# A change to a kernel

A Trainium2 kernel in Tile for eight cores. Each change is traced through the code before it is run; then its result is given, and at the end why.

## The inputs

From the reference program:

~~~python
D_MODEL = 2048
BATCH = 1
SEQ = 512
DEPTH = 1
N_MIXERS = 4
D_FF = 4 * D_MODEL
EPS = 1e-6
NEG = -1e30
FORCE = 1e30
CONV_WIDTH = 31
NSA_HEADS = 16
NSA_HEAD_DIM = D_MODEL // NSA_HEADS
NSA_KV_GROUPS = 4
NSA_HPG = NSA_HEADS // NSA_KV_GROUPS
CMP_BLOCK = 32
CMP_STRIDE = 16
SEL_BLOCK = 64
SEL_TOPK = 16
WINDOW = 512
NSA_Q_CHUNK = 32
POOL_WINDOWS = (2, 4, 8, 16)
POOL_GROUPS = len(POOL_WINDOWS)
POOL_GROUP_DIM = D_MODEL // POOL_GROUPS
MLA_HEADS = 16
MLA_NOPE_DIM = 128
MLA_ROPE_DIM = 64
MLA_V_DIM = 128
MLA_Q_RANK = 512
MLA_KV_RANK = 256
ROPE_THETA = 10000.0
MLA_Q_CHUNK = 128
N_USES = tuple((DEPTH - m + N_MIXERS - 1) // N_MIXERS for m in range(N_MIXERS))
kernel_name = "hybrid_conv_nsa_pool_mla_trunk"
~~~

The reference program's inputs, by name, type and shape, before any split over the cores:

~~~text
x: bfloat16 [1, 512, 2048]
c: bfloat16 [1, 2048]
ada_w: bfloat16 [1, 2048, 12288]
ada_b: bfloat16 [1, 12288]
norm1_g: bfloat16 [1, 2048]
norm2_g: bfloat16 [1, 2048]
mlp_w1: bfloat16 [1, 2048, 8192]
mlp_w2: bfloat16 [1, 8192, 2048]
final_g: bfloat16 [2048]
conv_w_in: bfloat16 [1, 2048, 4096]
conv_b_in: bfloat16 [1, 4096]
conv_w_dw: bfloat16 [1, 31, 2048]
conv_b_dw: bfloat16 [1, 2048]
conv_ln_g: bfloat16 [1, 2048]
conv_ln_b: bfloat16 [1, 2048]
conv_w_out: bfloat16 [1, 2048, 2048]
conv_b_out: bfloat16 [1, 2048]
nsa_w_q: bfloat16 [0, 2048, 2048]
nsa_w_kv_cmp: bfloat16 [0, 2048, 1024]
nsa_w_kv_slc: bfloat16 [0, 2048, 1024]
nsa_w_kv_win: bfloat16 [0, 2048, 1024]
nsa_cmp_pe: bfloat16 [0, 2, 32, 128]
nsa_cmp_w1: bfloat16 [0, 2, 32, 128, 128]
nsa_cmp_w2: bfloat16 [0, 2, 128, 128]
nsa_w_gate: bfloat16 [0, 2048, 48]
nsa_b_gate: bfloat16 [0, 48]
nsa_w_o: bfloat16 [0, 2048, 2048]
pool_w: bfloat16 [0, 4, 512, 512]
pool_b: bfloat16 [0, 2048]
pool_scale: bfloat16 [0, 2048]
mla_w_dq: bfloat16 [0, 2048, 512]
mla_q_norm_g: bfloat16 [0, 512]
mla_w_uq: bfloat16 [0, 512, 3072]
mla_w_dkv: bfloat16 [0, 2048, 320]
mla_kv_norm_g: bfloat16 [0, 256]
mla_w_uk: bfloat16 [0, 256, 2048]
mla_w_uv: bfloat16 [0, 256, 2048]
mla_w_o: bfloat16 [0, 2048, 2048]
~~~

## The kernel

This version passes the check below. Lines that stand in the diff are not repeated here, as marked.

~~~python
# ... lines 1 to 4 stand in the diff
CORES = ("core_a", "core_b", "hbm")
BF = mybir.dt.bfloat16
F32 = mybir.dt.float32
# ... lines 8 to 13 stand in the diff
EPS = 1e-6
XW = 32 + T + 4
def input_shard_spec():
    s = {}
    s["c"] = (None, CORES)
    s["ada_w"] = (None, CORES, None)
    s["norm2_g"] = (None, CORES)
    s["mlp_w1"] = (None, None, CORES)
    s["mlp_w2"] = (None, CORES, None)
    s["final_g"] = (CORES,)
    s["conv_w_dw"] = (None, None, CORES)
    s["conv_b_dw"] = (None, CORES)
    s["conv_ln_g"] = (None, CORES)
    s["conv_ln_b"] = (None, CORES)
    s["conv_w_out"] = (None, None, CORES)
# ... lines 29 to 35 stand in the diff
    for j in range(4):
        for m in range(8):
            k = 30 - 4 * m - j
            if k >= 0:
                t[k, 160 + j * 8 + m] = 0.5
    return t
def kernel(tc, ins, outs):
    nc = tc.nc
    out = outs[0]
    x = ins["x"][0]
    sp, act, pool, dve, pe = nc.sync, nc.scalar, nc.gpsimd, nc.vector, nc.tensor
    from contextlib import ExitStack
    es = ExitStack()
    with es:
        sb = es.enter_context(tc.sbuf_pool(name="sb", bufs=1))
# ... lines 51 to 57 stand in the diff
                    mybir.DependencyClass.Sync, mybir.DependencyReason.DATA), reason="order of the DMA queues")
        r_ada = sb.tile([128, 2, 8, 16], F32, name="r_ada")
        r_own = sb.tile([128, 8, 6], F32, name="r_own")
        r_g2 = sb.tile([128, 8, 2], F32, name="r_g2")
        r_ln = [sb.tile([128, 8, 4], F32, name=f"r_ln{c}") for c in range(NCH)]
        r_rms = [sb.tile([128, 8, 2], F32, name=f"r_rms{c}") for c in range(NCH)]
        r_vy = [sb.tile([128, 8, 2 * TC], BF, name=f"r_vy{c}") for c in range(NCH)]
        r_zf = [sb.tile([128, 8, 520], BF, name=f"r_zf{c}") for c in range(NCH)]
        shared = [r_ada[:], r_own[:], r_g2[:]] + [t[:] for g in (r_ln, r_rms, r_vy, r_zf) for t in g]
        cc = es.enter_context(tc.collective(replica_groups=[list(range(8))], shared_outs=shared, sems=25))
        sems = iter(cc.sems)
        def gather(dst, src):
            sem = next(sems)
            n = cc.remote_dma_broadcast_einops(dst, src, remote_sem=sem, repeat="R p f -> S p R f")
            cc.wait_inc(sem, n, acquire=[dst])
        def alltoall(dst, src):
            sem = next(sems)
            n = cc.remote_dma_broadcast_einops(dst, src, remote_sem=sem, rearrange="R p S f -> S p R f")
# ... lines 76 to 160 stand in the diff
            t = wk.tile([128, 16], F32, name="s_ada")
            done = dve.tensor_copy(t[:], pm[:])
            gather(r_ada[:, slot, :, :], t[:])
            return done
# ... lines 165 to 212 stand in the diff
            s1 = sb.tile([128, 16], BF, name="s1")
            dve.tensor_copy(s1[:], sh1[:])
            pc = pt.tile([128, 4], F32, name="pc", tag="sm")
            for h in range(2):
                for i in range(2):
                    for k in range(16):
                        pe.matmul(pc[:, 2 * h + i:2 * h + i + 1], win[:, k, h, i * 128:i * 128 + 128], s1[:, k:k + 1],
# ... lines 220 to 240 stand in the diff
            sq = wk.tile([128, 2, TC], BF, name="sq")
            for i in range(2):
                cp = pt.tile([128, TC], F32, name="cp", tag="tp")
                for m in range(8):
                    for g in range(4):
                        c0 = 32 + c * TC - 4 * m
# ... lines 247 to 254 stand in the diff
            for f, src in enumerate((u2s[c], sq)):
                for b in range(2):
                    for i in range(2):
                        pe.matmul(st[:, 2 * f + b:2 * f + b + 1], src[:, i, b * 128:(b + 1) * 128], ones[:],
                                  start=i == 0, stop=i == 1)
            ss = wk.tile([128, 4], F32, name="ss")
            dve.tensor_copy(ss[:], st[:])
            gather(r_ln[c][:], ss[:])
        def ln_rows(c):
            t = wk.tile([128, 4], F32, name="lnt")
            dve.tensor_reduce(t[:], r_ln[c][:].rearrange("p r f -> p f r"), axis=AX.X, op=OP.add)
            m2 = wk.tile([128, 2], F32, name="m2")
            dve.tensor_mul(m2[:], t[:, 0:2], t[:, 0:2])
            var = wk.tile([128, 2], F32, name="var")
            dve.scalar_tensor_tensor(var[:], t[:, 2:4], EPS, m2[:], OP.add, OP.subtract)
# ... lines 270 to 281 stand in the diff
                dve.tensor_mul(t1[:], u2s[c][:, i, :], bc[:, 0, :])
                t2 = wk.tile([128, TC], F32, name="t2", tag="t2")
                dve.tensor_sub(t2[:], t1[:], bc[:, 1, :])
                act.activation(vsend[c][:, i, :], t2[:], AF.Silu, bias=v2[:, 10 + i:11 + i], scale=v2[:, 8 + i:9 + i])
                gather(rv[:, :, i, :], vsend[c][:, i, :])
        own = sb.tile([128, 8], F32, name="own")
        a2 = sb.tile([128, 2], F32, name="a2")
        gb = sb.tile([128, 2], F32, name="gb")
        g2d = sb.tile([128, 2, 128], BF, name="g2d")
        zsend = [sb.tile([128, 2 * (TC + 1)], BF, name=f"zsend{c}") for c in range(NCH)]
        x1b = sb.tile([128, 2, T], BF, name="x1b")
        def own_mods(secs, dst):
# ... lines 294 to 300 stand in the diff
        def own_vectors():
            p2 = pt.tile([128, 64], BF, name="p2", tag="sm")
            pe.transpose(p2[:, 0:22], vec2[:], cst[0:22, 0:22])
            dve.tensor_copy(v2[:], p2[:, 0:22])
        def own_x():
            for i in range(2):
                pp = pt.tile([128, 4, 128], BF, name="ppo", tag="tp")
                for q in range(4):
                    pe.transpose(pp[:, q, :], xo[:, q, i * 128:(i + 1) * 128], ident)
                act.copy(xoT[:, i, :], pp[:].rearrange("p q t -> p (q t)"))
        def own_mods_use():
            o = own[:, 0:6]
            dve.tensor_reduce(o, r_own[:].rearrange("p r f -> p f r"), axis=AX.X, op=OP.add)
            dve.tensor_add(o, o, v2[:, 14:20])
            dve.scalar_tensor_tensor(a2[:], own[:, 4:6], 1.0, v2[:, 0:2], OP.add, OP.mult)
            dve.tensor_mul(gb[:], own[:, 0:2], v2[:, 12:14])
            for i in range(2):
                dve.tensor_copy(zsend[0][:, i * (TC + 1) + TC:i * (TC + 1) + TC + 1], own[:, 2 + i:3 + i])
                dve.tensor_scalar_add(xoT[:, i, :], xoT[:, i, :], gb[:, i:i + 1])
        def g2_use():
            o = own[:, 6:8]
            dve.tensor_reduce(o, r_g2[:].rearrange("p r f -> p f r"), axis=AX.X, op=OP.add)
            dve.tensor_add(o, o, v2[:, 20:22])
            for i in range(2):
                dve.tensor_scalar_mul(g2d[:, i, :], ident, own[:, 6 + i:7 + i])
        def w_out(c):
            W = TC + 1 if c == 0 else TC
# ... lines 328 to 346 stand in the diff
                for i in range(2):
                    pe.matmul(st[:, b:b + 1], sq[:, i, b * 128:(b + 1) * 128], ones[:], start=i == 0, stop=i == 1)
            ss = wk.tile([128, 2], F32, name="ss2")
            dve.tensor_copy(ss[:], st[:])
            gather(r_rms[c][:], ss[:])
        def rms_rows(c):
            t = wk.tile([128, 2], F32, name="rmt")
            dve.tensor_reduce(t[:], r_rms[c][:].rearrange("p r f -> p f r"), axis=AX.X, op=OP.add)
# ... lines 355 to 367 stand in the diff
                dve.tensor_mul(t1[:], acc[:, 0:TC], rb[:])
# ... lines 369 to 391 stand in the diff
            c, o = t0 // TC, t0 % TC
            return r_vy[c][:, :, 2 * o:2 * o + 2 * n]
        def f_view(q):
            t0, n = GR[q]
            c, b = t0 // TC, (t0 % TC) // 128
            return r_zf[c][:, :, b * 258:b * 258 + 258 * (n // 128)]
        ysend = {}
        w2 = []
        def mlp2(q, part):
            t0, n = GR[q]
            if part == 0:
                ysend[q] = sb.tile([128, 8, 2, n], BF, name=f"ysend{q}", tag=("X", "win", "ys2")[q])
            i = part
            for s in range(8):
                d = 2 * s + i
                acc = ps.tile([128, n], F32, name="acc2", tag="mm")
                for k in range(8):
                    pe.matmul(acc[:], w2[d // 8][:, k, (d % 8) * 128:(d % 8) * 128 + 128], hidb[:, k, t0:t0 + n],
                              start=k == 0, stop=k == 7)
                (dve.tensor_copy if s % 2 else act.copy)(ysend[q][:, s, i, :], acc[:])
            alltoall(y_view(q)[:, :, i * n:i * n + n], ysend[q][:, :, i, :])
        U16 = mybir.dt.uint16
        def reduce_out(q):
            t0, n = GR[q]
            nb = n // 128
            fs = wk.tile([128, 2, 258], BF, name="fs")
            yv = y_view(q).rearrange("p r (i t) -> p r i t", i=2)
            for b in range(nb):
                acc = ps.tile([128, 256], F32, name="accf", tag="mm")
                for i in range(2):
                    o = acc[:, i * 128:(i + 1) * 128]
                    pe.matmul(o, x1b[:, i, t0 + b * 128:t0 + b * 128 + 128], ident, start=True, stop=False)
                    for r in range(8):
                        pe.matmul(o, yv[:, r, i, b * 128:b * 128 + 128], g2d[:, i, :], start=False, stop=r == 7)
                junk = wk.tile([128, 256], BF, name="junk2")
                act.activation(junk[:], acc[:], AF.Square, accum_out=fs[:, b, 256:258].bitcast(F32))
                dve.tensor_mul(fs[:, b, 0:256], acc[:], fg[:])
            gather(f_view(q).bitcast(U16), fs[:, 0:nb, :].rearrange("p b f -> p (b f)").bitcast(U16))
        def store(q):
            t0, n = GR[q]
            for b in range(n // 128):
                v = f_view(q)[:, :, b * 258:b * 258 + 258]
                t = wk.tile([128, 1], F32, name="fst")
                stat = v[:, :, 256:258].bitcast(F32)
                dve.tensor_reduce(t[:], stat.rearrange("p r o -> p (o r)"), axis=AX.X, op=OP.add)
                dve.tensor_scalar(t[:], t[:], 1.0 / 2048, EPS, OP.mult, OP.add)
                rf = wk.tile([128, 1], F32, name="rf")
                pool.tensor_tensor(rf[:], t[:], mhalf[:, 0:1], OP.pow)
# ... lines 440 to 499 stand in the diff
        mlp2(1, 0)
        reduce_out(0)
        mlp2(1, 1)
        store(0)
        mlp2(2, 0)
        reduce_out(1)
        mlp2(2, 1)
        store(1)
        reduce_out(2)
        store(2)
~~~

## The check

Each version is built for the chip and then run in the instruction-level simulator with its race detector on. The run must end, and the outputs must be finite and agree with the reference within bounds. A version can fail by a data race, a semaphore race, a deadlock, NaN or inf, wrong values, a read of memory that it has not written, or a refusal by the build. The simulator fills memory that was never written with NaN and refuses most reads of bytes that still belong to an earlier tile. Tile gives a tile its slot at its first write; tiles of one tag take their slots in the order in which the code first writes them, while other ready work may be reordered; a deadlock over slots is found when the kernel is built.

## Change 1, to the kernel above

~~~diff
--- before.py
+++ after.py
@@ -1,4 +1,5 @@
 import numpy as np
+from ml_dtypes import bfloat16 as BF_NP
 import concourse.bass as bass
 import concourse.tile as tile
 from concourse import mybir
@@ -8,6 +9,7 @@
 AF = mybir.ActivationFunctionType
 OP = mybir.AluOpType
 AX = mybir.AxisListType
+E = mybir.EngineType
 T = 512
 TC = 256
 NCH = T // TC
@@ -29,7 +31,7 @@
     s["conv_b_out"] = (None, CORES)
     return s
 def _table():
-    t = np.zeros((128, 192), np.float32)
+    t = np.zeros((128, 192), BF_NP)
     t[:, :128] = np.eye(128)
     for p in range(128):
         t[p, 128 + p % 32] = 1.0
@@ -51,7 +53,7 @@
         wk = es.enter_context(tc.sbuf_pool(name="wk", bufs=2))
         ps = es.enter_context(tc.psum_pool(name="ps", bufs=4))
         pt = es.enter_context(tc.psum_pool(name="pt", bufs=2))
-        es.enter_context(tc.manual_schedule(engines={mybir.EngineType.PE, mybir.EngineType.Pool, mybir.EngineType.SP}))
+        es.enter_context(tc.manual_schedule(engines={E.PE, E.Pool, E.SP, E.DVE, E.Activation}))
         def after(later, *earlier):
             for e in earlier:
                 tc.add_manual_dep(later.ins, e.ins.name, mybir.DependencyInfo(
@@ -76,85 +78,71 @@
             cc.wait_inc(sem, n, acquire=[dst])
         xall = sb.tile([128, 4, 2048], BF, name="xall", tag="bigA")
         xt = [xall[:, t, :] for t in range(4)]
-        sp.dma_start(xt[0], x[0:128, :])
-        sp.dma_start(xt[1], x[128:256, :])
         ada = ins["ada_w"][0].rearrange("(k p) n -> p k n", p=128)
         adas = {}
-        def load_ada(sec):
+        pend = []
+        def load(dst, src, gate=None, depth=3):
+            ld = sp.dma_start(dst, src)
+            if gate is not None:
+                after(ld, gate)
+            if depth and len(pend) >= depth:
+                after(ld, pend[-depth])
+            pend.append(ld)
+            return ld
+        def load_x(t, **kw):
+            load(xt[t], x[t * 128:(t + 1) * 128, :], **kw)
+        def load_ada(sec, **kw):
             t = sb.tile([128, 2, 2048], BF, name=f"ada{sec}", tag="ada", bufs=3)
             adas[sec] = t
-            return [sp.dma_start(t[:, k, :], ada[:, k, sec * 2048:(sec + 1) * 2048]) for k in range(2)]
-        load_ada(1)
-        act.preload_act_table(AF.Silu)
+            for k in range(2):
+                load(t[:, k, :], ada[:, k, sec * 2048:(sec + 1) * 2048], **kw)
+        win = sb.tile([128, 16, 2, 256], BF, name="win", tag="win")
+        win_d = ins["conv_w_in"][0].rearrange("(k p) (h n) -> p k h n", p=128, h=2)
+        def load_win(k0, k1, **kw):
+            for h in range(2):
+                load(win[:, k0:k1, h, :], win_d[:, k0:k1, h, bass.ds(pid * 256, 256)], **kw)
         tab = nc.inline_tensor(_table(), name="tab")
         cst = sb.tile([128, 192], BF, name="cst")
-        pool.dma_start(cst[:], tab[:, :])
-        idf = sb.tile([128, 128], F32, name="idf")
-        pool.dma_start(idf[:], tab[:, 0:128])
         ident = cst[:, 0:128]
-        vec1 = sb.tile([50, 128], BF, name="vec1")
-        act.dma_start(vec1[0:2, :], ins["c"][0].rearrange("(k p) -> k p", p=128))
-        act.dma_start(vec1[2:18, :], ins["norm1_g"][0].rearrange("(k p) -> k p", p=128))
-        act.dma_start(vec1[18:50, :], ins["ada_b"][0, 0:4096].rearrange("(k p) -> k p", p=128))
+        vecc = sb.tile([2, 128], BF, name="vecc")
+        vec1 = sb.tile([48, 128], BF, name="vec1")
         wd = sb.tile([31, 256], BF, name="wd")
-        act.dma_start(wd[:], ins["conv_w_dw"][0])
+        vec2 = sb.tile([22, 128], BF, name="vec2")
+        row2 = lambda a: a.rearrange("(i p) -> i p", p=128)
+        act.dma_start(cst[:], tab[:, :])
+        act.dma_start(vecc[:], row2(ins["c"][0]))
+        act.preload_act_table(AF.Silu)
+        load_ada(1, depth=0)
+        load_x(0, depth=0)
+        pool.dma_start(vec1[0:16, :], ins["norm1_g"][0].rearrange("(k p) -> k p", p=128))
+        pool.dma_start(vec1[16:48, :], ins["ada_b"][0, 0:4096].rearrange("(k p) -> k p", p=128))
+        pool.dma_start(wd[:], ins["conv_w_dw"][0])
+        pool.dma_start(vec2[0:2, :], row2(ins["norm2_g"][0]))
+        pool.dma_start(vec2[6:8, :], row2(ins["conv_b_dw"][0]))
+        pool.dma_start(vec2[8:10, :], row2(ins["conv_ln_g"][0]))
+        pool.dma_start(vec2[10:12, :], row2(ins["conv_ln_b"][0]))
+        pool.dma_start(vec2[12:14, :], row2(ins["conv_b_out"][0]))
         pid = sp.partition_id()
-        win = sb.tile([128, 16, 2, 256], BF, name="win", tag="win")
-        win_d = ins["conv_w_in"][0].rearrange("(k p) (h n) -> p k h n", p=128, h=2)
-        def load_win(q):
-            for h in range(2):
-                sp.dma_start(win[:, 4 * q:4 * q + 4, h, :],
-                             win_d[:, 4 * q:4 * q + 4, h, bass.ds(pid * 256, 256)])
-        load_win(0)
-        load_win(1)
+        load_win(0, 2, depth=0)
         ones = sb.tile([128, 1], BF, name="ones")
         dve.memset(ones[:], 1.0 / 2048)
         mhalf = sb.tile([128, 4], F32, name="mhalf")
         dve.memset(mhalf[:], -0.5)
         X = sb.tile([128, 8, XW], BF, name="X", tag="X")
         dve.memset(X[:, :, 0:40], 0.0)
-        p1 = pt.tile([128, 64], BF, name="p1", tag="sm")
-        pe.transpose(p1[:, 0:50], vec1[:], cst[0:50, 0:50])
-        v1 = sb.tile([128, 50], F32, name="v1")
-        dve.tensor_copy(v1[:], p1[:, 0:50])
+        pc_ = pt.tile([128, 2], BF, name="pc_", tag="sm")
+        pe.transpose(pc_[:], vecc[:], cst[0:2, 0:2])
         cs = sb.tile([128, 2], BF, name="cs")
-        act.activation(cs[:], v1[:, 0:2], AF.Silu)
-        pw = pt.tile([128, 64], F32, name="pw", tag="sm")
-        for j in range(4):
-            for g in range(8):
-                pe.matmul(pw[32 * j:32 * j + 32, 8 * g:8 * g + 8], wd[:, 32 * g:32 * g + 32],
-                          cst[0:31, 160 + 8 * j:168 + 8 * j], start=True, stop=True)
-        wt = sb.tile([128, 64], F32, name="wt")
-        dve.tensor_copy(wt[:], pw[:])
-        wc = sb.tile([128, 64, 32], BF, name="wc")
-        ssq = sb.tile([128, 4, 2], F32, name="ssq")
-        rs1 = sb.tile([128, 4], F32, name="rs1")
-        hT = sb.tile([128, 16, T], BF, name="hT", tag="bigB")
-        xoT = sb.tile([128, 2, T], F32, name="xoT")
-        def norm_x(t):
-            junk = wk.tile([128, 2, 1024], BF, name="junk", tag="o")
-            act.activation(junk[:, 0, :], xt[t][:, 0:1024], AF.Square, accum_out=ssq[:, t, 0:1])
-            dve.scalar_tensor_tensor(junk[:, 1, :], xt[t][:, 1024:2048], 1.0, xt[t][:, 1024:2048], OP.mult, OP.mult,
-                                     accum_out=ssq[:, t, 1:2])
-            ms = wk.tile([128, 1], F32, name="ms")
-            dve.tensor_add(ms[:], ssq[:, t, 0:1], ssq[:, t, 1:2])
-            dve.tensor_scalar(ms[:], ms[:], 1.0 / 2048, EPS, OP.mult, OP.add)
-            pool.tensor_tensor(rs1[:, t:t + 1], ms[:], mhalf[:, 0:1], OP.pow)
-            dve.tensor_scalar_mul(xt[t], xt[t], rs1[:, t:t + 1])
-        def transpose_x(t):
-            for g in range(2):
-                pp = pt.tile([128, 8, 128], BF, name="pp", tag="tp")
-                for k in range(8):
-                    pe.transpose(pp[:, k, :], xt[t][:, (8 * g + k) * 128:(8 * g + k + 1) * 128], ident)
-                (dve.tensor_copy if g else act.copy)(hT[:, 8 * g:8 * g + 8, t * 128:(t + 1) * 128], pp[:])
-        norm_x(0)
-        norm_x(1)
-        transpose_x(0)
-        def ada_cols(dst, sec):
-            for b in range(16):
-                for k in range(2):
+        act.activation(cs[:], pc_[:], AF.Silu)
+        p1 = pt.tile([128, 48], BF, name="p1", tag="sm")
+        pe.transpose(p1[:], vec1[:], cst[0:48, 0:48])
+        v1 = sb.tile([128, 48], F32, name="v1")
+        dve.tensor_copy(v1[:], p1[:])
+        def ada_cols(dst, sec, first=True):
+            for k in range(2):
+                for b in range(16):
                     pe.matmul(dst[:, b:b + 1], adas[sec][:, k, b * 128:(b + 1) * 128], cs[:, k:k + 1],
-                              start=k == 0, stop=k == 1)
+                              start=first and k == 0 and b == 0, stop=k == 1, skip_group_check=True)
         def mod_gather(slot, sec):
             pm = pt.tile([128, 16], F32, name="pm1", tag="sm")
             ada_cols(pm[:], sec)
@@ -165,48 +153,89 @@
         def mod_sum(slot, sec):
             m = sb.tile([128, 16], F32, name=f"mod{sec}")
             dve.tensor_reduce(m[:], r_ada[:, slot, :, :].rearrange("p r f -> p f r"), axis=AX.X, op=OP.add)
-            dve.tensor_add(m[:], m[:], v1[:, 18 + 16 * sec:34 + 16 * sec])
+            dve.tensor_add(m[:], m[:], v1[:, 16 + 16 * sec:32 + 16 * sec])
             return m
         sent = mod_gather(0, 1)
-        transpose_x(1)
-        sc1 = mod_sum(0, 1)
+        load_win(2, 4, gate=sent, depth=0)
+        load_x(1, depth=0)
+        load_win(4, 8, depth=0)
+        load_win(8, 12, depth=5)
+        load_win(12, 16, depth=5)
+        load_ada(0, depth=4)
+        load_x(2)
+        ssq = sb.tile([128, 4], F32, name="ssq")
+        rs1 = sb.tile([128, 4], F32, name="rs1")
+        rsb = sb.tile([128, T], F32, name="rsb")
+        hT = sb.tile([128, 16, T], BF, name="hT", tag="bigB")
+        xoT = sb.tile([128, 2, T], F32, name="xoT")
         a1 = sb.tile([128, 16], F32, name="a1")
-        dve.scalar_tensor_tensor(a1[:], sc1[:], 1.0, v1[:, 2:18], OP.add, OP.mult)
-        after(sp.dma_start(xt[2], x[256:384, :]), sent)
-        sp.dma_start(xt[3], x[384:512, :])
-        load_win(2)
-        load_win(3)
-        load_ada(0)
+        def square_x(t):
+            junk = wk.tile([128, 2048], BF, name="junk", tag="o")
+            act.activation(junk[:], xt[t], AF.Square, accum_out=ssq[:, t:t + 1])
+        def scale_t(dst, pp, k0, n):
+            dve.tensor_tensor(dst, pp, a1[:, k0:k0 + n].unsqueeze(2).broadcast_to([128, n, 128]), OP.mult)
+        def transpose_x(t, pieces=1, between=None):
+            pps = []
+            for g in range(2):
+                pp = pt.tile([128, 8, 128], BF, name="pp", tag="tp")
+                for k in range(8):
+                    pe.transpose(pp[:, k, :], xt[t][:, (8 * g + k) * 128:(8 * g + k + 1) * 128], ident)
+                pps.append(pp)
+            if between:
+                between()
+            for g in range(2):
+                n = 8 // pieces if g == 0 else 8
+                for k in range(0, 8, n):
+                    scale_t(hT[:, 8 * g + k:8 * g + k + n, t * 128:(t + 1) * 128], pps[g][:, k:k + n, :], 8 * g + k, n)
+        def start_scale():
+            sc1 = mod_sum(0, 1)
+            dve.scalar_tensor_tensor(a1[:], sc1[:], 1.0, v1[:, 0:16], OP.add, OP.mult)
+        def row_scale(c):
+            ms = wk.tile([128, 2], F32, name="ms")
+            dve.tensor_scalar(ms[:], ssq[:, 2 * c:2 * c + 2], 1.0 / 2048, EPS, OP.mult, OP.add)
+            pool.tensor_tensor(rs1[:, 2 * c:2 * c + 2], ms[:], mhalf[:, 0:2], OP.pow)
+            h = halves(rs1[:, 2 * c:2 * c + 2], 2)
+            bc = pt.tile([128, TC], F32, name="bcr", tag="sm")
+            for b in range(2):
+                bcast(bc[:, b * 128:(b + 1) * 128], h, b)
+            act.copy(rsb[:, c * TC:(c + 1) * TC], bc[:])
+        def halves(col, n):
+            h = wk.tile([128, 2, 4], BF, name="hl")
+            dve.tensor_copy(h[:, 0, 0:n], col)
+            dve.tensor_sub(h[:, 1, 0:n], col, h[:, 0, 0:n])
+            return h
+        def bcast(dst, h, b):
+            for q in range(2):
+                pe.matmul(dst, h[:, q, b:b + 1].broadcast_to([128, 128]), ident, start=q == 0, stop=q == 1)
+        wc = sb.tile([128, 64, 32], BF, name="wc")
+        def conv_weights():
+            pw = pt.tile([128, 64], F32, name="pw", tag="sm")
+            for j in range(4):
+                for g in range(8):
+                    pe.matmul(pw[32 * j:32 * j + 32, 8 * g:8 * g + 8], wd[:, 32 * g:32 * g + 32],
+                              cst[0:31, 160 + 8 * j:168 + 8 * j], start=True, stop=True)
+            wt = sb.tile([128, 64], F32, name="wt")
+            dve.tensor_copy(wt[:], pw[:])
+            dve.tensor_tensor(wc[:], cst[:, 128:160].unsqueeze(1).broadcast_to([128, 64, 32]),
+                              wt[:].unsqueeze(2).broadcast_to([128, 64, 32]), OP.mult)
         xo = sb.tile([128, 4, 256], BF, name="xo")
-        sp.dma_start(xo[:], x.rearrange("(t p) d -> p t d", p=128)[:, :, bass.ds(pid * 256, 256)])
-        vec2 = sb.tile([22, 128], BF, name="vec2")
-        row2 = lambda a: a.rearrange("(i p) -> i p", p=128)
-        act.dma_start(vec2[0:2, :], row2(ins["norm2_g"][0]))
-        sp.dma_start(vec2[2:6, :], ins["conv_b_in"][0].rearrange("(h n) -> h n", h=2)[:, bass.ds(pid * 256, 256)]
-                     .rearrange("h (i p) -> h i p", p=128))
-        act.dma_start(vec2[6:8, :], row2(ins["conv_b_dw"][0]))
-        act.dma_start(vec2[8:10, :], row2(ins["conv_ln_g"][0]))
-        act.dma_start(vec2[10:12, :], row2(ins["conv_ln_b"][0]))
-        act.dma_start(vec2[12:14, :], row2(ins["conv_b_out"][0]))
-        sp.dma_start(vec2[14:22, :], ins["ada_b"][0, 4096:].rearrange("(s n) -> s n", s=4)[:, bass.ds(pid * 256, 256)]
-                     .rearrange("s (i p) -> s i p", p=128))
         fg = sb.tile([128, 256], BF, name="fg")
         wout = sb.tile([128, 16, 256], BF, name="wout", tag="wout")
         w1 = sb.tile([128, 16, 1024], BF, name="w1")
         w1_d = ins["mlp_w1"][0].rearrange("(k p) n -> p k n", p=128)
         def load_w1(half):
-            return [sp.dma_start(w1[:, 4 * q:4 * q + 4, half * 512:half * 512 + 512],
-                                 w1_d[:, 4 * q:4 * q + 4, half * 512:half * 512 + 512]) for q in range(4)]
+            for q in range(8):
+                load(w1[:, 2 * q:2 * q + 2, half * 512:half * 512 + 512],
+                     w1_d[:, 2 * q:2 * q + 2, half * 512:half * 512 + 512])
         def w_in_acc():
             return [ps.tile([128, 2, TC], F32, name="acc", tag="mm") for _ in range(2)]
-        def w_in(c, acc, ks):
+        def w_in(c, acc, ks, b0, b1):
             for k in ks:
-                v = hT[:, k, c * TC:(c + 1) * TC]
-                dve.tensor_scalar_mul(v, v, a1[:, k:k + 1])
+                v = hT[:, k, c * TC + b0 * 128:c * TC + b1 * 128]
                 for i in range(2):
                     for h in range(2):
-                        pe.matmul(acc[i][:, h, :], win[:, k, h, i * 128:i * 128 + 128], v,
-                                  start=k == 0 and h == 0, stop=k == 15, skip_group_check=True)
+                        pe.matmul(acc[i][:, h, b0 * 128:b1 * 128], win[:, k, h, i * 128:i * 128 + 128], v,
+                                  start=k == 0 and h == 0 and b0 == 0, stop=k == 15, skip_group_check=True)
         v2 = sb.tile([128, 22], F32, name="v2")
         bin_ = sb.tile([128, 4], F32, name="bin_")
         def c0_bias(sh1):
@@ -220,21 +249,28 @@
                                   start=k == 0, stop=k == 15)
             dve.tensor_add(bin_[:], pc[:], v2[:, 2:6])
             dve.tensor_scalar_mul(bin_[:, 2:4], bin_[:, 2:4], 0.5)
-        def glu(c, acc):
+        def glu_rows(c, acc):
+            r = rsb[:, c * TC:(c + 1) * TC]
+            gs, vs = [], []
+            for i in range(2):
+                g = wk.tile([128, TC], F32, name="gg", tag="t1")
+                dve.tensor_mul(g[:], acc[i][:, 1, :], r)
+                gs.append(g)
+                v = wk.tile([128, TC], F32, name="gv", tag="t2")
+                dve.tensor_mul(v[:], acc[i][:, 0, :], r)
+                vs.append(v)
+            return gs, vs
+        def glu(c, gs, vs):
             u = wk.tile([128, 2, TC], BF, name="u")
             for i in range(2):
-                th = wk.tile([128, TC], F32, name="th", tag="t1")
-                act.activation(th[:], acc[i][:, 1, :], AF.Tanh, bias=bin_[:, 2 + i:3 + i], scale=0.5)
-                tmp = wk.tile([128, TC], F32, name="glu", tag="t2")
-                dve.scalar_tensor_tensor(tmp[:], acc[i][:, 0, :], bin_[:, i:i + 1], th[:], OP.add, OP.mult)
-                dve.scalar_tensor_tensor(u[:, i, :], acc[i][:, 0, :], bin_[:, i:i + 1], tmp[:], OP.add, OP.add)
+                act.activation(gs[i][:], gs[i][:], AF.Tanh, bias=bin_[:, 2 + i:3 + i], scale=0.5)
+                act.activation(vs[i][:], vs[i][:], AF.Identity, bias=bin_[:, i:i + 1])
+                dve.scalar_tensor_tensor(u[:, i, :], gs[i][:], 1.0, vs[i][:], OP.add, OP.mult)
             for g in range(4):
                 for j in range(4):
                     c0 = 32 + c * TC + j
                     (act.copy if j == 3 else dve.tensor_copy)(X[32 * j:32 * j + 32, g::4, c0:c0 + TC],
                                                               u[32 * g:32 * g + 32, :, :])
-        def bcast(dst, col):
-            pe.matmul(dst, col.broadcast_to([128, 128]), idf[:], start=True, stop=True)
         vsend = [sb.tile([128, 2, TC], BF, name=f"vsend{c}") for c in range(NCH)]
         u2s = [sb.tile([128, 2, TC], BF, name=f"u2_{c}") for c in range(NCH)]
         def conv(c):
@@ -247,8 +283,8 @@
                         pe.matmul(cp[32 * g:32 * g + 32, :], wc[:, (4 * i + g) * 8 + m, :],
                                   X[:, 4 * i + g, c0:c0 + TC], start=m == 0, stop=m == 7,
                                   tile_position=(0, 32 * g))
+                act.activation(sq[:, i, :], cp[:], AF.Square, bias=v2[:, 6 + i:7 + i])
                 dve.tensor_scalar_add(u2s[c][:, i, :], cp[:], v2[:, 6 + i:7 + i])
-                act.activation(sq[:, i, :], cp[:], AF.Square, bias=v2[:, 6 + i:7 + i])
             return sq
         def ln_stats(c, sq):
             st = pt.tile([128, 4], F32, name="st", tag="sm")
@@ -270,12 +306,12 @@
             rm = wk.tile([128, 4], F32, name="rm")
             pool.tensor_tensor(rm[:, 0:2], var[:], mhalf[:, 0:2], OP.pow)
             dve.tensor_mul(rm[:, 2:4], rm[:, 0:2], t[:, 0:2])
-            return rm
+            return halves(rm[:], 4)
         def ln_silu(c, rm):
             bc = pt.tile([128, 2, TC], F32, name="bc", tag="tp")
             for f in range(2):
                 for b in range(2):
-                    bcast(bc[:, f, b * 128:(b + 1) * 128], rm[:, 2 * f + b:2 * f + b + 1])
+                    bcast(bc[:, f, b * 128:(b + 1) * 128], rm, 2 * f + b)
             rv = r_vy[c][:].rearrange("p r (i t) -> p r i t", i=2)
             for i in range(2):
                 t1 = wk.tile([128, TC], F32, name="t1", tag="t1")
@@ -294,7 +330,7 @@
             n = len(secs)
             pm = pt.tile([128, n, 16], F32, name="pm2", tag="sm")
             for q, s in enumerate(secs):
-                ada_cols(pm[:, q, :], s)
+                ada_cols(pm[:, q, :], s, q == 0)
             t = sb.tile([128, 8, n, 2], F32, name=f"s_own{n}")
             dve.tensor_copy(t[:], pm[:].rearrange("p s (r i) -> p r s i", i=2))
             alltoall(dst[:], t[:].rearrange("p r s i -> p r (s i)"))
@@ -328,19 +364,20 @@
             sq = wk.tile([128, 2, TC], BF, name="sq")
             rv = r_vy[c][:].rearrange("p r (i t) -> p r i t", i=2)
             accs = [ps.tile([128, TC], F32, name="acco", tag="mm") for _ in range(2)]
-            for i in range(2):
-                for kk in range(2):
+            for kk in range(2):
+                for i in range(2):
                     for r in range(8):
                         pe.matmul(accs[i][:], wout[:, 2 * r + kk, i * 128:(i + 1) * 128], rv[:, r, kk, :],
                                   start=kk + r == 0, stop=kk == 1 and r == 7)
+            for i in range(2):
                 x1 = wk.tile([128, TC], F32, name="x1")
                 dve.scalar_tensor_tensor(x1[:], accs[i][:], own[:, i:i + 1], xoT[:, i, c * TC:(c + 1) * TC],
                                          OP.mult, OP.add)
-                done = dve.tensor_scalar_mul(zsend[c][:, i * W:i * W + TC], x1[:], a2[:, i:i + 1])
+                dve.tensor_scalar_mul(zsend[c][:, i * W:i * W + TC], x1[:], a2[:, i:i + 1])
+                gather(r_zf[c][:, :, i * W:i * W + W], zsend[c][:, i * W:i * W + W])
                 act.activation(sq[:, i, :], x1[:], AF.Square)
                 act.copy(x1b[:, i, c * TC:(c + 1) * TC], x1[:])
-                gather(r_zf[c][:, :, i * W:i * W + W], zsend[c][:, i * W:i * W + W])
-            return sq, done
+            return sq
         def rms_stats(c, sq):
             st = pt.tile([128, 2], F32, name="st2", tag="sm")
             for b in range(2):
@@ -355,13 +392,28 @@
             dve.tensor_scalar_add(t[:], t[:], EPS)
             rm = wk.tile([128, 2], F32, name="rm2")
             pool.tensor_tensor(rm[:], t[:], mhalf[:, 0:2], OP.pow)
-            return rm
+            return halves(rm[:], 2)
         c1 = sb.tile([128, 8], F32, name="c1")
         hidb = sb.tile([128, 8, T], BF, name="hid", tag="wout")
-        def mlp1(c, rm):
+        late = []
+        def mlp1(c, ms):
             W = TC + 1 if c == 0 else TC
+            for m in ms:
+                acc = ps.tile([128, 512], F32, name="acc1", tag="mm")
+                for i in range(2):
+                    for r in range(8):
+                        pe.matmul(acc[:, 0:W], w1[:, 2 * r + i, m * 128:(m + 1) * 128],
+                                  r_zf[c][:, r, i * W:i * W + W], start=i + r == 0, stop=i == 1 and r == 7)
+                late.append((c, m, acc))
+        def mlp1_rows(c, rm):
             rb = wk.tile([128, TC], F32, name="rb")
-            def evict(m, acc):
+            bc = pt.tile([128, TC], F32, name="bc2", tag="tp")
+            for b in range(2):
+                bcast(bc[:, b * 128:(b + 1) * 128], rm, b)
+            act.copy(rb[:], bc[:])
+            return rb
+        def mlp1_evict(rb):
+            for c, m, acc in late:
                 if c == 0:
                     dve.tensor_copy(c1[:, m:m + 1], acc[:, TC:TC + 1])
                 t1 = wk.tile([128, TC], F32, name="t1", tag="t1")
@@ -369,23 +421,7 @@
                 t2 = wk.tile([128, TC], F32, name="t2", tag="t2")
                 act.activation(t2[:], t1[:], AF.Relu, bias=c1[:, m:m + 1])
                 act.activation(hidb[:, m, c * TC:(c + 1) * TC], t2[:], AF.Square)
-            late = []
-            for m in range(8):
-                acc = ps.tile([128, 512], F32, name="acc1", tag="mm")
-                for i in range(2):
-                    for r in range(8):
-                        pe.matmul(acc[:, 0:W], w1[:, 2 * r + i, m * 128:(m + 1) * 128],
-                                  r_zf[c][:, r, i * W:i * W + W], start=i + r == 0, stop=i == 1 and r == 7)
-                late.append((m, acc))
-                if m == 1:
-                    bc = pt.tile([128, TC], F32, name="bc2", tag="tp")
-                    for b in range(2):
-                        bcast(bc[:, b * 128:(b + 1) * 128], rm[:, b:b + 1])
-                    act.copy(rb[:], bc[:])
-                if m >= 1:
-                    for l in late:
-                        evict(*l)
-                    late = []
+            late.clear()
         GR = [(0, 256), (256, 128), (384, 128)]
         def y_view(q):
             t0, n = GR[q]
@@ -440,60 +476,85 @@
                 o = wk.tile([128, 8, 256], BF, name="o", tag="o")
                 dve.tensor_scalar_mul(o[:], v[:, :, 0:256], rf[:])
                 sp.dma_start(out[0, t0 + b * 128:t0 + b * 128 + 128, :], o[:].rearrange("p r f -> p (r f)"))
+        pp0 = transpose_x(0, 2, start_scale)
+        square_x(0)
         acc0 = w_in_acc()
-        w_in(0, acc0, range(0, 8))
-        dve.tensor_tensor(wc[:], cst[:, 128:160].unsqueeze(1).broadcast_to([128, 64, 32]),
-                          wt[:].unsqueeze(2).broadcast_to([128, 64, 32]), OP.mult)
-        norm_x(2)
-        norm_x(3)
-        w_in(0, acc0, range(8, 12))
+        w_in(0, acc0, range(0, 4), 0, 1)
+        conv_weights()
+        square_x(1)
+        transpose_x(1)
+        w_in(0, acc0, range(0, 4), 1, 2)
+        row_scale(0)
+        w_in(0, acc0, range(4, 12), 0, 2)
+        load_x(3)
+        load(xo[:], x.rearrange("(t p) d -> p t d", p=128)[:, :, bass.ds(pid * 256, 256)])
+        sp.dma_start(vec2[2:6, :], ins["conv_b_in"][0].rearrange("(h n) -> h n", h=2)[:, bass.ds(pid * 256, 256)]
+                     .rearrange("h (i p) -> h i p", p=128))
+        sp.dma_start(vec2[14:22, :], ins["ada_b"][0, 4096:].rearrange("(s n) -> s n", s=4)[:, bass.ds(pid * 256, 256)]
+                     .rearrange("s (i p) -> s i p", p=128))
+        for q in range(4):
+            load(wout[:, 4 * q:4 * q + 4, :], ins["conv_w_out"][0].rearrange("(k p) n -> p k n", p=128)[:, 4 * q:4 * q + 4, :])
+        load_ada(2)
+        load_ada(3)
+        w_in(0, acc0, range(12, 16), 0, 2)
+        mod_gather(1, 0)
+        pool.dma_start(fg[:], ins["final_g"][:].partition_broadcast(128))
+        load_ada(4)
+        gv0 = glu_rows(0, acc0)
         transpose_x(2)
-        w_in(0, acc0, range(12, 16))
-        transpose_x(3)
+        square_x(2)
         own_vectors()
-        acc1 = w_in_acc()
-        w_in(1, acc1, range(0, 4))
-        sent = mod_gather(1, 0)
-        after(sp.dma_start(wout[:], ins["conv_w_out"][0].rearrange("(k p) n -> p k n", p=128)), sent)
-        load_ada(2)
-        w_in(1, acc1, range(4, 9))
         sh1 = mod_sum(1, 0)
         c0_bias(sh1)
-        glu(0, acc0)
-        load_ada(3)
-        load_ada(4)
-        pool.dma_start(fg[:], ins["final_g"][:].partition_broadcast(128))
-        w_in(1, acc1, range(9, 16))
+        acc1 = w_in_acc()
+        w_in(1, acc1, range(0, 16), 0, 1)
+        glu(0, *gv0)
+        transpose_x(3)
+        square_x(3)
+        sq0 = conv(0)
+        w_in(1, acc1, range(0, 8), 1, 2)
+        ln_stats(0, sq0)
+        row_scale(1)
+        w_in(1, acc1, range(8, 16), 1, 2)
+        load_w1(0)
+        gv1 = glu_rows(1, acc1)
+        rm0 = ln_rows(0)
+        ln_silu(0, rm0)
+        glu(1, *gv1)
         own_x()
-        sq0 = conv(0)
-        glu(1, acc1)
-        load_w1(0)
-        ln_stats(0, sq0)
         own_mods([2, 3, 4], r_own)
-        rm0 = ln_rows(0)
+        sq1 = conv(1)
         own_mods_use()
-        sq1 = conv(1)
-        ln_silu(0, rm0)
+        load_w1(1)
+        sqa = w_out(0)
         ln_stats(1, sq1)
         rm1 = ln_rows(1)
         ln_silu(1, rm1)
-        sqa, zdone = w_out(0)
         rms_stats(0, sqa)
-        rma = rms_rows(0)
-        after(load_w1(1)[0], zdone)
         load_ada(5)
         w2_d = ins["mlp_w2"][0].rearrange("(k p) n -> p k n", p=128)
         for q in range(2):
             t = sb.tile([128, 8, 1024], BF, name=f"w2_{q}", tag="bigB" if q else "bigA")
-            for kk in range(4):
-                sp.dma_start(t[:, 2 * kk:2 * kk + 2, :], w2_d[:, 2 * kk:2 * kk + 2, q * 1024:(q + 1) * 1024])
+            for kk in range(8):
+                load(t[:, kk:kk + 1, :], w2_d[:, kk:kk + 1, q * 1024:(q + 1) * 1024])
             w2.append(t)
-        sqb, _ = w_out(1)
+        mlp1(0, [0, 1])
+        rma = rms_rows(0)
+        sqb = w_out(1)
+        rba = mlp1_rows(0, rma)
+        mlp1_evict(rba)
+        mlp1(0, [2])
         rms_stats(1, sqb)
-        mlp1(0, rma)
+        mlp1_evict(rba)
+        for m in range(3, 8):
+            mlp1(0, [m])
+            mlp1_evict(rba)
         rmb = rms_rows(1)
-        mlp1(1, rmb)
+        rbb = mlp1_rows(1, rmb)
         own_mods([5], r_g2)
+        for m in range(8):
+            mlp1(1, [m])
+            mlp1_evict(rbb)
         g2_use()
         mlp2(0, 0)
         mlp2(0, 1)
~~~

### Trace

1. The diff, hunk by hunk.
- Imports and `_table`: the inline table becomes bf16; `E` names engine types.
- `manual_schedule`: adds `E.DVE` and `E.Activation` to PE, Pool and SP.
- Loads: `load`/`pend` throttle SP DMAs; `vec1` splits into `vecc` [2,128] and `vec1` [48,128]; `cst` loads on ACT; `idf` is gone.
- `ada_cols`: k outer, one `start` per bank, `first` argument.
- Norm: x is transposed raw, `a1` is applied on PSUM eviction into `hT`, and the row scale is kept in `rsb`; `halves` and the new `bcast` split a column into two bf16 parts.
- `w_in`: takes a token-block range; `glu` splits into `glu_rows` (tags `t1`, `t2`) and `glu`.
- `conv`, `w_out`: reordered; gathers are sent earlier.
- `mlp1`: splits into matmuls, `mlp1_rows`, `mlp1_evict` with a shared `late`.
- Main sequence: rewritten.

2. Table and vectors. `act.dma_start(cst[:], tab[:, :])` is now bf16 to bf16. The Trainium skill's DMA page gives casts to GpSimd only, so the bf16 table is what makes this legal. `vecc` is written by ACT and transposed into `pc_` [128,2]; `cs` comes from it. `v1[:, 0:16]` holds norm1_g and 16:48 holds ada_b; `mod_sum` reads `16 + 16 * sec:32 + 16 * sec`, which is 16:32 or 32:48. Rows of `vec2`: 0:2, 6:14 on Pool, 2:6 and 14:22 on SP, all written before `own_vectors`. Closed.

3. Does a single `start` suffice in `ada_cols`? Trip k=0,b=0 clears the bank's bits and writes column 0; k=0,b=1..15 find clear bits and overwrite; k=1 adds. With `own_mods([2,3,4])`, q=1 and 2 pass `first=False`; their columns of the same bank were cleared by q=0. Closed by `start=first and k == 0 and b == 0`, given the Trainium skill's PSUM rule that `first_mm` clears the whole bank on the written quadrants.

4. `w_in` blocks. An accumulator is 2*256*4 = 2048 bytes, one bank. `w_in(0, acc0, range(0, 4), 0, 1)` starts at k=0,h=0; h=1 and the later b0=1 call meet clear bits and overwrite; k=4..15 add on both blocks. For c=1, 16 trips on block 0, then 8 and 8 on block 1, which never restarts the bank. Closed.

5. Arithmetic. Accumulator times `rsb` gives the normed product, `bin_[:, 2:4]` is halved, tanh takes scale inside `bias=bin_[:, 2 + i:3 + i], scale=0.5`, and u = (th+1)*(v+b), equal to the old expression. `bcast` contracts a column against `ident`, giving out[m,n] = h[n], in high and low parts. `glu_rows` has one PSUM input per multiply. Closed.

6. SP order. `load_ada(3)` reuses the slot of ada1, read by the first `mod_gather`; `load_ada(4)` reuses ada0's, read in `mod_gather(1, 0)`, which the code writes earlier; `load_ada(5)` follows `own_mods([2, 3, 4], r_own)`. Each `pend[-depth]` is an earlier load. No cycle there.

7. PSUM slots. "mm" has 4: acc0 s0,s1; acc1 s2,s3; acco of w_out(0) s0,s1; m=0,1 s2,s3; acco of w_out(1) s0,s1. The next, m=2, needs a freed slot, and `mlp1_evict(rba)` precedes `mlp1(0, [2])`. `hidb` shares tag "wout"; its first write in that evict follows `w_out(1)`. "tp": both `pp` tiles of a transpose are filled before either is drained, exactly 2 slots. Closed.

8. Remote buffers. A remote `y` into `r_vy[0]` needs the remote's mlp1(0), which needs this core's i=1 gather, sent after `accs[1]` finishes all its reads of `rv`. Semaphores: 2+2+2+4+4+2+6+3 = 25. Closed.

9. SBUF slots of `wk`, `bufs=2`, tags `t1` and `t2`. Question: `glu_rows` now returns live tiles; does anything take those tags before `glu` consumes them?
`glu_rows` writes `g = wk.tile([128, TC], F32, name="gg", tag="t1")` twice and `v = ... name="gv", tag="t2"` twice. One call fills both slots of each tag.
Chunk 0: `gv0 = glu_rows(0, acc0)`, then transpose_x(2), square_x(2), own_vectors, mod_sum, c0_bias, w_in, `glu(0, *gv0)`. None of those takes `t1` or `t2`. Chunk 0 closes.

10. Chunk 1. The sequence is
`gv1 = glu_rows(1, acc1)`
`rm0 = ln_rows(0)`
`ln_silu(0, rm0)`
`glu(1, *gv1)`.
`ln_silu` holds, in the printed context, `t1 = wk.tile([128, TC], F32, name="t1", tag="t1")` and then `dve.tensor_mul(t1[:], u2s[c][:, i, :], bc[:, 0, :])`, with `t2` likewise tagged `"t2"`.
By count, tag `t1` goes gg(0,0) a, gg(0,1) b, gg(1,0) a, gg(1,1) b, then `t1` of ln_silu(0), i=0, on a. Slot a is freed only when every accessor of gg(1,0) has finished. The last of those accessors are the ACT `activation(gs[i][:], gs[i][:], AF.Tanh, ...)` and the DVE `scalar_tensor_tensor(u[:, i, :], gs[i][:], 1.0, vs[i][:], ...)`, both in `glu(1, *gv1)`, written after `ln_silu(0, rm0)`.

11. Can DVE run the glu instruction first? `E.DVE` and `E.Activation` are now in `manual_schedule`, so the queues follow the code's order, and the Trainium skill says that the VectorE and ScalarE queues are strict FIFO. DVE stands at the `tensor_mul` into `t1`, waiting for slot a; the only thing that frees a is a DVE instruction behind it. The ACT side is similar: the Silu of `ln_silu(0)` is ahead of the Tanh and waits for `t2`, which comes from the blocked DVE.

12. Is there an escape? A third slot would be needed: `wk` is opened with `bufs=2`, and the `gg` and `gv` tiles give no `bufs` of their own. Another pool or tag would be needed in `ln_silu`: the printed line uses `wk` and `"t1"`. An earlier last reader of gg(1,0) would be needed: `gs` is read only in `glu`. Before the change `th` and `glu` temporaries were born and consumed inside one `glu` call, so the tag was never held across another function. The cycle is therefore real and independent of timing.

13. Remaining places. `mlp1_evict` also uses `t1` and `t2`, but by then nothing holds them. `halves` has two slots of `hl`, each consumed by the following `bcast` calls before the third request. No further fault found.

14. Weighing. The only fault found is the slot cycle of steps 10 to 12: with the manual order on DVE, the first `t1` of `ln_silu(0)` waits for a release that lies behind it on the same engine. It holds on every core and every schedule, and a slot deadlock is found when the kernel is built, before any value, race or NaN can be observed. The forecast is a deadlock over the `t1` slots of `wk`.

Verdict before the run: it deadlocks (chance of passing: 4 in 100).

### Result

The version deadlocked.

~~~text
concourse.bass_interp.DeadlockException: Deadlock detected!
Tile ada5_1228 (needed by I-1229, InstDMACopy from kernel.py::85) is waiting for a slot of tag 'ada' of pool 'sb' (bufs=3); all of that tag's slots are held by ada2_409, ada3_412, ada4_469.
Tile t1_885 (needed by I-886, InstTensorTensor from kernel.py::318) is waiting for a slot of tag 't1' (without tag= or offset=, a tile's tag is its name) of pool 'wk' (bufs=2); all of that tag's slots are held by gg_856, gg_860.
Tile ppo_928 (needed by I-929, InstMatmult from kernel.py::345) is waiting for a slot of tag 'tp' of pool 'pt' (bufs=2); all of that tag's slots are held by bc_876, ppo_922.
If the tiles on a line above must be live at the same time, raise bufs= for their tag or give some of them another tag.
Core 0, ins I-888, InstTensorTensor from kernel.py::320 deadlocked waiting for instruction I-886, InstTensorTensor from kernel.py::318 to complete in instruction I-888
Core 0, ins I-889, InstActivation from kernel.py::321 deadlocked waiting for instruction I-888, InstTensorTensor from kernel.py::320 to complete in instruction I-889
Core 0, ins I-890, InstRemoteDMABroadcastHostgenTriggerAnt from kernel.py::73 deadlocked waiting for instruction I-889, InstActivation from kernel.py::321 to complete in instruction I-890
Core 0, ins I-891, InstRemoteWaitInc from kernel.py::74 deadlocked waiting for instruction I-890, InstRemoteDMABroadcastHostgenTriggerAnt from kernel.py::73 to complete in instruction I-891
Core 0, ins I-893, InstTensorTensor from kernel.py::318 deadlocked waiting for instruction I-886, InstTensorTensor from kernel.py::318 to start in instruction I-893
Core 0, ins I-893, InstTensorTensor from kernel.py::318 deadlocked waiting for instruction I-888, InstTensorTensor from kernel.py::320 to start in instruction I-893
Core 0, ins I-895, InstTensorTensor from kernel.py::320 deadlocked waiting for instruction I-893, InstTensorTensor from kernel.py::318 to complete in instruction I-895
[cut]
~~~

## Trying a fix

Steps 10 to 12 found this fault: t1_885 waits while gg_856 and gg_860 hold both slots until `glu(1, *gv1)`. The ada5_1228 and ppo_928 lines look downstream; the message is cut. Consuming `gv1` before `ln_silu(0, rm0)` supplies the release without more SBUF or undoing the split.

~~~diff
--- before.py
+++ after.py
@@ -520,6 +520,6 @@
         gv1 = glu_rows(1, acc1)
         rm0 = ln_rows(0)
+        glu(1, *gv1)
         ln_silu(0, rm0)
-        glu(1, *gv1)
         own_x()
         own_mods([2, 3, 4], r_own)
~~~

Both slots of `t1` and of `t2` are released by earlier instructions before `ln_silu(0, rm0)` asks for them. `glu(1, *gv1)` needs only `gv1`, `bin_` and `X`, all prepared earlier, and takes no PSUM slot. `rm0` stays live across it, in tag `hl`, which `glu` leaves alone. Space and the semaphore count are unchanged. The remaining risk is a race or another wait in the rewritten tail, hidden by this deadlock; recounting tags `mm`, `tp`, `sq` and `ada` finds none. Chance of passing: 85 in 100.

The patched version passed the check.

The patched version passed, which confirms that the crossed order was the fault and that the waits on `ada` and `tp` went with it; it was not run on a chip. The patch cures the fault for the check and keeps the split of `glu`. It gives up having chunk 0's `ln_silu` sends ahead of chunk 1's gating on VectorE and ScalarE.

## Why change 1 failed

The deciding rule is that tiles of one tag share its `bufs` slots and a slot is released only after its tile's last use; under `manual_schedule` that use cannot move ahead of a waiting instruction written earlier on its engine. The first half is Tile's allocation rule, the second is step 11's inference from the added engines. Before the change, `th` and the temporary named `glu` were written and consumed within one `glu` call.

On a chip. The build stops while the instructions are being ordered, so no program exists and nothing reaches a chip.

The trace in hindsight. No second fault showed once the slot cycle was gone. Steps 9 to 12 decided the case. Step 11 inferred that the added engines keep written order; I-893 waiting for I-888 to start fits it but does not prove it, and its wait for I-886 could also come from the order of first writes within tag `t1`. Recounts agree: step 8's semaphores total 25, and step 4's accumulator is 2048 bytes. The `ada5_1228` line is no fault of step 6, since `load_ada(5)` waits for the blocked `own_mods`. The patched version's pass supports the closings of steps 2 to 8 and 13, though no run tested them one by one.

To carry over. When a change splits a helper so that its tiles outlive the call, and puts the engines that use them under manual order, list every tile of the same tag written between the two halves and compare the live count with `bufs`.
